# A change to a kernel

A Trainium2 kernel in Tile. Each change is traced through the code before it is run; then its result is given, and at the end why.

## The reference

~~~python
import numpy as np
def setup_inputs():
    batch, m, k, n = 16, 512, 1024, 768
    return {
        "x": np.random.randn(batch, m, k).astype(np.float32),
        "weight": np.random.randn(k, n).astype(np.float32),
        "sub_value": np.random.randn(batch, m, n).astype(np.float32),
    }
def reference(x: np.ndarray, weight: np.ndarray, sub_value: np.ndarray) -> np.ndarray:
    return (np.matmul(x, weight) - sub_value).astype(np.float32)
import numpy as _np_drawn
_drawn = setup_inputs
def setup_inputs():
    _np_drawn.random.seed(147538502)
    return _drawn()
~~~

## The kernel

This version passes the check below.

~~~python
from contextlib import ExitStack
import concourse.bass as bass
import concourse.tile as tile
from concourse import bass_utils, mybir
from concourse._compat import with_exitstack
from concourse.ordered_engine_set import OrderedEngineSet
P = 128
Q = 32
F32 = mybir.dt.float32
F16 = mybir.dt.float16
SEGMENTS = [(at, 8) for at in range(0, 64, 8)]
NX, NSO = 16, 32
N16, NXT, NPT, NPO = 4, 4, 2, 3
N16P, NXTP = 2, 1
TA = 2
CA = 2
LEAD_DVE = 7
LEAD_TURN = 5
EARLY = 4
PER = 6
HEAD = 3
ON_DVE = frozenset(range(10, 60, 6))
HEAD_SLOT = None
LOOP = (4, 6, 10)
TRANSFERS = [
    ('x', 0, 1), ('w', 0, 1), ('x', 1, 1), ('w', 1, 1), ('x', 2, 1), ('w', 2, 1),
    ('x', 3, 2), ('w', 3, 1), ('s', 0, 1), ('x', 5, 3), ('s', 1, 3), ('x', 8, 4),
    ('s', 4, 4), ('x', 12, 4), ('s', 8, 8), ('x', 16, 2), ('x', 18, 6), ('s', 16, 8),
    ('x', 24, 8), ('o', 0, 8), ('s', 24, 8), ('x', 32, 8), ('s', 32, 8), ('x', 40, 8),
    ('o', 8, 8), ('o', 16, 8), ('s', 40, 8), ('x', 48, 8), ('s', 48, 8), ('x', 56, 7), ('p', 63, 1),
    ('o', 24, 8), ('o', 32, 8), ('s', 56, 8), ('o', 40, 8), ('o', 48, 8), ('o', 56, 5),
    ('o', 61, 2), ('o', 63, 1),
]
PARTS = (120, 125), (0, 120), (125, 128)
class Queue:
    def __init__(self, nc, engine):
        self.nc, self.engine, self.ops, self.seen = nc, engine, [], {}
    def add(self, make, waits=(), then=None, always=False):
        need = []
        for sem, value in waits:
            if value > 0 and (always or self.seen.get(sem.name, 0) < value):
                self.seen[sem.name] = value
                need.append((sem, value))
        self.ops.append((make, need, then))
    def emit(self, ops, value=lambda sem, v: v, after=lambda sem: None):
        for make, need, then in ops:
            for sem, v in need[:-1]:
                self.engine.wait_ge(sem, value(sem, v))
                after(sem)
            ins = make()
            if need:
                sem, v = need[-1]
                ins.wait_op(sem, value(sem, v), "sem-ge")
                after(sem)
            if then:
                ins.then_inc(*then)
    def emit_loop(self, bodies):
        first, second = bodies[0], bodies[1]
        sems, firsts, steps = {}, {}, {}
        for one in bodies:
            assert [[s.name for s, _ in n] for _, n, _ in one] == [[s.name for s, _ in n] for _, n, _ in first]
        for make, need, then in first:
            for sem, v in need:
                sems[sem.name] = sem
                firsts.setdefault(sem.name, []).append(v)
        later = {}
        for make, need, then in second:
            for sem, v in need:
                later.setdefault(sem.name, []).append(v)
        grow = {s: later[s][0] - firsts[s][0] for s in firsts}
        for n, one in enumerate(bodies):
            at = {s: iter(v) for s, v in firsts.items()}
            for _, need, _ in one:
                for sem, v in need:
                    assert v == next(at[sem.name]) + n * grow[sem.name]
        for s, v in firsts.items():
            steps[s] = [b - a for a, b in zip(v, v[1:] + [v[0] + grow[s]])]
        regs = {s: self.engine.alloc_register(f"at_{s}") for s in sems}
        for s, r in regs.items():
            self.engine.reg_mov(r, firsts[s][0])
        left = {s: iter(v) for s, v in steps.items()}
        def after(sem):
            step = next(left[sem.name])
            if step:
                self.engine.reg_add(regs[sem.name], regs[sem.name], step)
        with self.nc.Fori(0, len(bodies), engines=OrderedEngineSet([self.engine.engine]), head_slot=HEAD_SLOT):
            self.emit(first, value=lambda sem, v: regs[sem.name], after=after)
@with_exitstack
def kernel_body(
    ctx: ExitStack,
    tc: tile.TileContext,
    x: bass.AP,
    weight: bass.AP,
    sub_value: bass.AP,
    out: bass.AP,
):
    nc = tc.nc
    x_flat = x.flatten_outer_dims()
    sub_flat = sub_value.flatten_outer_dims()
    out_flat = out.flatten_outer_dims()
    M_TOT, K = x_flat.shape
    _, N = weight.shape
    n_mt = M_TOT // P
    NS = N // 2
    KW = K // 2
    n_c = KW // P
    def view(flat, at, n):
        first, size = next(one for one in SEGMENTS if one[0] <= at < sum(one))
        assert at + n <= first + size
        rows = flat[first * P : (first + size) * P].rearrange("(p j) c -> p j c", p=P, j=size)
        return rows[:, at - first : at - first + n]
    w_c = weight.rearrange("(c p r) n -> c p r n", p=P, r=2)
    section = ctx.enter_context(ExitStack())
    section.enter_context(tc.tile_critical(no_gpsimd_drain=True))
    def sbuf(name, shape, dtype):
        return ctx.enter_context(nc.sbuf_tensor(name, shape, dtype)).ap()
    def psum(name, shape, dtype):
        return ctx.enter_context(nc.psum_tensor(name, shape, dtype)).ap()
    ident = sbuf("ident", [P, P], F32)
    ones = sbuf("ones", [P, Q], F32)
    along = sbuf("along", [P, Q], F32)
    across = sbuf("across", [P, Q], F32)
    w_sb = sbuf("w_sb", [P, n_c, 2, N], F16)
    x_ring = sbuf("x_ring", [P, NX, K], F32)
    so_ring = sbuf("so_ring", [P, NSO, N], F32)
    x16_b = sbuf("x16_b", [P, N16, K], F16)
    xt_b = sbuf("xt_b", [P, NXT, K], F16)
    x16p_b = sbuf("x16p_b", [P, N16P, 2, K], F16)
    xtp_b = sbuf("xtp_b", [P, NXTP, 2, K], F16)
    idle_w = sbuf("idle_w", [P, P], F16)
    stub = sbuf("stub", [P, 2], F16)
    mark = sbuf("mark", [P, 1], F32)
    idle_x = sbuf("idle_x", [P, 512], F16)
    pt_b = psum("pt_b", [P, NPT, K], F16)
    po_b = psum("po_b", [P, NPO, 2, 512], F32)
    counter = {}
    for name in ("ident", "idle", "w", "cast", "evac", "pair", "turn", "mul", "finish"):
        counter[name] = tc.alloc_semaphore(name)
    so_far = dict.fromkeys(counter, 0)
    def count(name):
        so_far[name] += 1
        return (counter[name], 1)
    sp, pe = Queue(nc, nc.sync), Queue(nc, nc.tensor)
    act, dve, pool = Queue(nc, nc.scalar), Queue(nc, nc.vector), Queue(nc, nc.gpsimd)
    pool.add(lambda: nc.gpsimd.memset(idle_w, 0.0), then=count("idle"))
    pool.add(lambda: nc.gpsimd.memset(idle_x, 0.0), then=count("idle"))
    dve.add(lambda: nc.vector.memset(ones, 1.0), then=count("ident"))
    dve.add(lambda: nc.vector.memset(ident, 0.0), then=count("ident"))
    dve.add(lambda: nc.vector.tensor_tensor_scan(
        out=along, data0=ones, data1=ones, initial=0.0, op0=mybir.AluOpType.mult, op1=mybir.AluOpType.add,
    ), waits=[(counter["ident"], 1)], then=count("ident"))
    dve.add(lambda: nc.vector.transpose(across, along), waits=[(counter["ident"], 3)], then=count("ident"))
    for a in range(P // Q):
        here = slice(a * Q, (a + 1) * Q)
        dve.add(lambda here=here: nc.vector.tensor_tensor(
            out=ident[here, here], in0=along[here], in1=across[here], op=mybir.AluOpType.is_equal,
        ), waits=[(counter["ident"], 4)], then=count("ident"))
    made = so_far["ident"]
    ready = (counter["pair"], counter["evac"])
    def loaded_matmul(out, weights, moving, start, stop):
        with nc.discard():
            full = nc.tensor.matmul(out, weights, moving, start=start, stop=stop).ins
        return nc.tensor.add_instruction(mybir.InstMatmult(
            name=nc.get_next_instruction_name(), engine=full.engine, ins=list(full.ins), outs=list(full.outs),
            start_tensor_calc=full.start_tensor_calc, stop_tensor_calc=full.stop_tensor_calc,
            tile_size=full.tile_size, tile_position=full.tile_position, ldweights=False,
        ))
    landed = {}
    cast_at, evac_at, pair_at, turn_at, mul_at, finish_at, w_at = {}, {}, {}, {}, {}, {}, {}
    slot = {}
    used = dict.fromkeys(("x16", "xt", "x16p", "xtp", "pt", "po"), 0)
    holder = {}
    def take(pool_name, n, mi):
        b = used[pool_name] % n
        used[pool_name] += 1
        slot[pool_name, mi] = b
        before = holder.get((pool_name, b))
        holder[pool_name, b] = mi
        return b, before
    todo = list(TRANSFERS)
    done = {"w": set(), "x": set(), "s": set(), "o": set(), "cast": set(), "finish": set()}
    staged = {}
    lanes = []
    of_x, of_s, of_o = {}, {}, {}
    known = set()
    def lane(tag):
        for one in lanes:
            if one["tags"] <= known:
                break
        else:
            one = {"sem": tc.alloc_semaphore(f"lane{len(lanes)}"), "value": 0, "tags": set()}
            lanes.append(one)
        one["value"] += 16
        one["tags"].add(tag)
        return one["sem"], one["value"]
    def issue():
        nonlocal known
        while todo:
            kind, at, n = todo[0]
            span = set(range(at, at + n))
            old = {t - NX if kind == "x" else t - NSO for t in span}
            need, by = {
                "w": (set(), "o"),
                "x": ({t for t in old if t >= 0}, "cast"),
                "p": ({at - NX}, "cast"),
                "s": ({t for t in old if t >= 0}, "o"),
                "o": (span, "finish"),
            }[kind]
            if not need <= done[by]:
                return
            todo.pop(0)
            done["x" if kind == "p" else kind] |= span
            if kind == "p":
                here, there = x_ring[:, at % NX], view(x_flat, at, 1)[:, 0]
                waits, landed["x", at] = [(counter["cast"], cast_at[at - NX]), *landed["x", at - 1]], []
                for low, high in PARTS:
                    sem = tc.alloc_semaphore(f"part{low}")
                    pool.add(lambda low=low, high=high, here=here, there=there: nc.gpsimd.dma_start(
                        out=here[low:high], in_=there[low:high], max_dma_last_dim=2048,
                    ), waits, (sem, 16))
                    landed["x", at].append((sem, 16))
                continue
            if kind == "w":
                first = NSO - 2 * (n_c - at)
                st = so_ring[:, first : first + 2]
                sem, value = lane((kind, at))
                sp.add(lambda st=st, at=at: nc.sync.dma_start(out=st, in_=w_c[at]), then=(sem, 16))
                for r in range(2):
                    dve.add(
                        lambda at=at, r=r, st=st: nc.vector.tensor_copy(out=w_sb[:, at, r], in_=st[:, r]),
                        waits=[(sem, value)], then=count("w"),
                    )
                    staged[first + r] = so_far["w"]
                w_at[at] = so_far["w"]
                continue
            ring, size, flat = {
                "x": (x_ring, NX, x_flat), "s": (so_ring, NSO, sub_flat), "o": (so_ring, NSO, out_flat)
            }[kind]
            here = ring[:, at % size : at % size + n]
            there = view(flat, at, n)
            waits = []
            if kind == "x" and need:
                waits.append((counter["cast"], max(cast_at[t] for t in need)))
                last = max(need, key=lambda t: cast_at[t])
                known |= {tag for t, tag in of_x.items() if t in cast_at and cast_at[t] <= cast_at[last]}
            if kind == "s":
                for t in need:
                    waits += landed["o", t]
                    known.add(of_o[t])
                for t in span:
                    if t % NSO in staged:
                        waits.append((counter["w"], staged.pop(t % NSO)))
                        known |= {("w", c) for c in w_at if w_at[c] <= waits[-1][1]}
            if kind == "o":
                waits.append((counter["finish"], max(finish_at[t] for t in need)))
                known |= {of_s[t] for t in finish_at if finish_at[t] <= max(finish_at[u] for u in need)}
            sem, value = lane((kind, at))
            for t in span:
                landed[kind, t] = [(sem, value)]
                {"x": of_x, "s": of_s, "o": of_o}[kind][t] = (kind, at)
            if kind == "o":
                here, there = there, here
            sp.add(lambda here=here, there=there: nc.sync.dma_start(out=here, in_=there), waits, (sem, 16))
    def cast(mi):
        assert mi in done["x"]
        done["cast"].add(mi)
        x_in = x_ring[:, mi % NX]
        first = mi - mi % 2
        waits = list(landed["x", mi])
        if first in ON_DVE:
            if mi == first:
                b, before = take("x16p", N16P, mi)
                if before is not None:
                    waits.append((counter["pair"], pair_at[before]))
            to = x16p_b[:, slot["x16p", first], mi - first]
        else:
            b, before = take("x16", N16, mi)
            if before is not None:
                waits.append((counter["turn"], turn_at[before]))
            to = x16_b[:, b]
        act.add(lambda: nc.scalar.copy(out=to, in_=x_in), waits, count("cast"))
        cast_at[mi] = so_far["cast"]
        issue()
    def transposes(mi):
        def one(c):
            def f():
                waits = []
                if c == 0:
                    b, before = take("pt", NPT, mi)
                    waits.append((counter["cast"], cast_at[mi]))
                    if before is not None:
                        waits.append((counter["evac"], evac_at[before]))
                b = slot["pt", mi]
                words = pt_b[:, b].bitcast(F32)[:, c * P : (c + 1) * P]
                from_ = x16_b[:, slot["x16", mi]].bitcast(F32)[:, c * P : (c + 1) * P]
                last = c == n_c - 1
                pe.add(lambda: nc.tensor.transpose(words, from_, ident), waits, count("turn") if last else None)
                if last:
                    turn_at[mi] = so_far["turn"]
                    waits = [(counter["turn"], turn_at[mi])]
                    if mi - mi % 2 == EARLY:
                        if mi == EARLY:
                            take("xtp", NXTP, mi)
                        to = xtp_b[:, slot["xtp", EARLY], mi - EARLY]
                    else:
                        d, before = take("xt", NXT, mi)
                        if before is not None:
                            waits.append((counter["mul"], mul_at[before]))
                        to = xt_b[:, d]
                    act.add(lambda: nc.scalar.copy(out=to, in_=pt_b[:, b]), waits, count("evac"))
                    evac_at[mi] = so_far["evac"]
            return f
        return [one(c) for c in range(n_c)]
    def transposes_dve(mi):
        x16 = x16p_b[:, slot["x16p", mi]].bitcast(F32).rearrange("p j (c q) -> p (j c) q", c=n_c)
        blocks = [(a, b) for a in range(P // Q) for b in range(P // Q)]
        def one(n, a, b):
            def f():
                waits = []
                if n == 0:
                    d, before = take("xtp", NXTP, mi)
                    waits.append((counter["cast"], cast_at[mi + 1]))
                    if before is not None:
                        waits.append((counter["mul"], mul_at[before + 1]))
                xt = xtp_b[:, slot["xtp", mi]].bitcast(F32).rearrange("p j (c m) -> p (j c) m", c=n_c)
                last = n == len(blocks) - 1
                dve.add(lambda: nc.vector.transpose(
                    xt[b * Q : (b + 1) * Q, :, a * Q : (a + 1) * Q],
                    x16[a * Q : (a + 1) * Q, :, b * Q : (b + 1) * Q],
                ), waits, count("pair") if last else None)
                if last:
                    pair_at[mi] = so_far["pair"]
            return f
        return [one(n, a, b) for n, (a, b) in enumerate(blocks)]
    def matmuls(mi, c):
        first = mi - mi % 2
        on_dve = first in ON_DVE or first == EARLY
        waits = []
        if c == 0:
            b, before = take("po", NPO, mi)
            if on_dve:
                waits.append((counter["pair"], pair_at[first]))
            if not on_dve:
                waits.append((counter["evac"], evac_at[mi]))
            elif mi == first:
                waits.append((counter["evac"], evac_at[mi + 1 if mi == EARLY else mi - 1]))
            if before is not None:
                waits.append((counter["finish"], finish_at[before]))
        if mi < HEAD:
            waits.append((counter["w"], w_at[c]))
        xt = xtp_b[:, slot["xtp", first], mi - first] if on_dve else xt_b[:, slot["xt", mi]]
        po = po_b[:, slot["po", mi]]
        for r in range(2):
            weights = xt[:, 2 * P * c + r : 2 * P * (c + 1) : 2]
            pe.add(lambda weights=weights: nc.tensor.ldweights(weights, tile_position=(0, 0)), [w for w in waits if w[0] in ready])
            waits = [w for w in waits if w[0] not in ready]
            for h in range(2):
                last = c == n_c - 1 and r == 1 and h == 1
                pe.add(lambda r=r, h=h, weights=weights: loaded_matmul(
                    po[:, h, :NS],
                    weights,
                    w_sb[:, c, r, h * NS : (h + 1) * NS],
                    start=(c == 0 and r == 0),
                    stop=(c == n_c - 1 and r == 1),
                ), waits, count("mul") if last else None)
                waits = []
        if c == n_c - 1:
            mul_at[mi] = so_far["mul"]
    def finish(mi):
        assert mi in done["s"]
        done["finish"].add(mi)
        o = so_ring[:, mi % NSO].rearrange("p (h n) -> p h n", h=2)
        po = po_b[:, slot["po", mi]]
        dve.add(lambda: nc.vector.tensor_tensor(
            out=o, in0=po[:, :, :NS], in1=o, op=mybir.AluOpType.subtract
        ), [*landed["s", mi], (counter["mul"], mul_at[mi])], count("finish"))
        finish_at[mi] = so_far["finish"]
        issue()
    issue()
    def idle(n):
        pe.add(lambda: nc.tensor.ldweights(idle_w, tile_position=(0, 0)), [(counter["idle"], 2)])
        for _ in range(n):
            pe.add(lambda: loaded_matmul(po_b[:, NPO - 1, 0], idle_w, idle_x, start=True, stop=True))
    def lead(mi):
        return LEAD_DVE if mi - mi % 2 in ON_DVE else TA + CA
    def transpose_tile(mi):
        for f in transposes(mi):
            f()
    idle(13)
    cast(0)
    pe.add(lambda: loaded_matmul(po_b[:, NPO - 1, 0], idle_w, idle_x, start=True, stop=True), [(counter["ident"], made)])
    transpose_tile(0)
    idle(5)
    matmuls(0, 0)
    cast(1)
    transpose_tile(1)
    idle(4)
    matmuls(0, 1)
    matmuls(1, 0)
    matmuls(1, 1)
    cast(2)
    transpose_tile(2)
    idle(3)
    matmuls(0, 2)
    matmuls(1, 2)
    for c in range(3):
        matmuls(2, c)
    cast(3)
    transpose_tile(3)
    for mi in range(HEAD):
        matmuls(mi, 3)
        finish(mi)
    cast(HEAD + 1)
    transpose_tile(HEAD + 1)
    ahead = HEAD + TA
    if EARLY is not None:
        cast(HEAD + 2)
        tr = transposes(HEAD + 2)
        for c in range(n_c):
            matmuls(HEAD, c)
            for f in tr[2 * c : 2 * c + 2] if c < 2 else []:
                f()
        finish(HEAD)
        ahead += 1
    if EARLY is not None:
        pool.add(lambda: nc.gpsimd.memset(mark, 0.0), [(counter["evac"], evac_at[EARLY + 1])], count("pair"))
        pair_at[EARLY] = so_far["pair"]
    for mi in range(ahead, n_mt):
        if mi - lead(mi) <= HEAD:
            cast(mi)
    waiting = []
    marks = {}
    for mi in range(HEAD + (EARLY is not None), n_mt):
        marks[mi] = len(pe.ops)
        if LOOP and mi >= LOOP[0] and (mi - LOOP[0]) % LOOP[1] == 0 and mi <= LOOP[0] + LOOP[1] * LOOP[2]:
            pe.seen.clear()
        t = mi + TA
        tr = transposes(t) if ahead <= t < n_mt and t - t % 2 not in ON_DVE else []
        for c in range(n_c):
            matmuls(mi, c)
            if tr:
                tr[c]()
        for t in range(max(mi, ahead), n_mt + 2 * (EARLY is not None)):
            if t - (lead(t) if t < n_mt else LEAD_DVE) == mi:
                cast(t) if t < n_mt else act.add(
                    lambda t=t: nc.scalar.copy(out=stub[:, t - n_mt : t - n_mt + 1], in_=ident[:, :1]), [(counter["ident"], made)], count("cast")
                )
        finish(mi)
        if mi + LEAD_TURN in ON_DVE:
            waiting += transposes_dve(mi + LEAD_TURN)
        for f in waiting[:PER]:
            f()
        del waiting[:PER]
    assert not todo
    marks[n_mt] = len(pe.ops)
    for q in (sp, pool, act, dve):
        q.emit(q.ops)
    first, size, times = LOOP
    pe.emit(pe.ops[: marks[first]])
    ends = [marks[first + size * n] for n in range(times + 1)]
    pe.emit_loop([pe.ops[a:b] for a, b in zip(ends, ends[1:])])
    pe.emit(pe.ops[ends[-1] :])
    left = [one for one in lanes if not one["tags"] <= known]
    last = next(one for one in left if of_o[n_mt - 1] in one["tags"])
    for one in left:
        if one is not last:
            nc.sync.wait_ge(one["sem"], one["value"])
    section.close()
    with tc.tile_critical(sync_engine=mybir.EngineType.SP, no_gpsimd_drain=True):
        nc.sync.wait_ge(last["sem"], last["value"])
_INS = ['x', 'weight', 'sub_value']
_OUTS = [((16, 512, 768), 'float32')]
def kernel(**inputs):
    import numpy as _np
    import concourse.bacc as _bacc
    import concourse.tile as _tile
    from concourse import mybir as _mybir
    from concourse.bass_utils import run_bass_kernel_spmd as _run
    nc = _bacc.Bacc("TRN2", target_bir_lowering=False, num_devices=1)
    arrays, args = {}, []
    for name in _INS:
        a = _np.ascontiguousarray(inputs[name])
        if a.dtype.kind in "iu":
            a = a.astype(_np.int64)
        arrays[f"in_{name}_dram"] = a
        args.append(nc.dram_tensor(f"in_{name}_dram", a.shape, _mybir.dt.from_np(a.dtype), kind="ExternalInput").ap())
    for i, (shape, dtype) in enumerate(_OUTS):
        dt = _mybir.dt.from_np(_np.dtype(dtype))
        args.append(nc.dram_tensor(f"out_{i}_dram", shape, dt, kind="ExternalOutput").ap())
    with _tile.TileContext(nc) as tc:
        kernel_body(tc, *args)
    r = _run(nc, [arrays], core_ids=[0])
    got = tuple(r.results[0][f"out_{i}_dram"] for i in range(len(_OUTS)))
    return got[0]
~~~

## The check

Each version is built for the chip and then run in the instruction-level simulator with its race detector on. The run must end, and the outputs must be finite and agree with the reference within bounds. A version can fail by a data race, a semaphore race, a deadlock, NaN or inf, wrong values, a read of memory that it has not written, or a refusal by the build. The simulator fills memory that was never written with NaN and refuses most reads of bytes that still belong to an earlier tile. Tile gives a tile its slot at its first write; tiles of one tag take their slots in the order in which the code first writes them, while other ready work may be reordered; a deadlock over slots is found when the kernel is built. The race detector takes semaphore waits and drains, with what follows from them, as order. Queue order serves between TensorE's matmuls and transposes, except in the row-tile case below; on another engine it does not order a compute instruction's write after an earlier compute instruction's read, whatever the distance. It also counts as data races, when nothing orders them, two engines on one PSUM bank and 32-partition quadrant, reads included; two matmuls from different row tiles of one tiling mode into one bank and quadrant; and two Pool instructions in which different Q7 cores both read or both write the same 16 partitions, the cores being counted from each operand's start partition. A wait on an engine's compute instruction covers its earlier compute instructions. Most reads of SBUF or PSUM bytes last written under another tensor's name are refused, padding included.

## Change 1, to the kernel above

~~~diff
--- before.py
+++ after.py
@@ -26,12 +26,12 @@
     ('x', 0, 1), ('w', 0, 1), ('x', 1, 1), ('w', 1, 1), ('x', 2, 1), ('w', 2, 1),
     ('x', 3, 2), ('w', 3, 1), ('s', 0, 1), ('x', 5, 3), ('s', 1, 3), ('x', 8, 4),
     ('s', 4, 4), ('x', 12, 4), ('s', 8, 8), ('x', 16, 2), ('x', 18, 6), ('s', 16, 8),
-    ('x', 24, 8), ('o', 0, 8), ('s', 24, 8), ('x', 32, 8), ('s', 32, 8), ('x', 40, 8),
-    ('o', 8, 8), ('o', 16, 8), ('s', 40, 8), ('x', 48, 8), ('s', 48, 8), ('x', 56, 7), ('p', 63, 1),
+    ('x', 24, 8), ('o', 0, 8), ('s', 24, 8), ('x', 32, 6), ('p', 38, 2), ('s', 32, 8), ('x', 40, 8),
+    ('o', 8, 8), ('o', 16, 8), ('s', 40, 8), ('x', 48, 8), ('s', 48, 8), ('x', 56, 6), ('p', 62, 2),
     ('o', 24, 8), ('o', 32, 8), ('s', 56, 8), ('o', 40, 8), ('o', 48, 8), ('o', 56, 5),
     ('o', 61, 2), ('o', 63, 1),
 ]
-PARTS = (120, 125), (0, 120), (125, 128)
+PARTS = [(j, low, low + 15) for j in range(2) for low in range(0, 120, 15)] + [(j, 120, 128) for j in range(2)]
 class Queue:
     def __init__(self, nc, engine):
         self.nc, self.engine, self.ops, self.seen = nc, engine, [], {}
@@ -202,7 +202,7 @@
             need, by = {
                 "w": (set(), "o"),
                 "x": ({t for t in old if t >= 0}, "cast"),
-                "p": ({at - NX}, "cast"),
+                "p": (old, "cast"),
                 "s": ({t for t in old if t >= 0}, "o"),
                 "o": (span, "finish"),
             }[kind]
@@ -211,14 +211,18 @@
             todo.pop(0)
             done["x" if kind == "p" else kind] |= span
             if kind == "p":
-                here, there = x_ring[:, at % NX], view(x_flat, at, 1)[:, 0]
-                waits, landed["x", at] = [(counter["cast"], cast_at[at - NX]), *landed["x", at - 1]], []
-                for low, high in PARTS:
-                    sem = tc.alloc_semaphore(f"part{low}")
-                    pool.add(lambda low=low, high=high, here=here, there=there: nc.gpsimd.dma_start(
-                        out=here[low:high], in_=there[low:high], max_dma_last_dim=2048,
+                here, there = x_ring[:, at % NX : at % NX + n], view(x_flat, at, n)
+                waits = [(counter["cast"], max(cast_at[t] for t in old))]
+                if at > NSO + 8:
+                    waits += landed["x", at - 1]
+                for t in span:
+                    landed["x", t] = []
+                for k, (j, low, high) in enumerate(PARTS):
+                    sem = tc.alloc_semaphore(f"part{at}_{k}")
+                    pool.add(lambda j=j, low=low, high=high, here=here, there=there: nc.gpsimd.dma_start(
+                        out=here[low:high, j], in_=there[low:high, j], max_dma_last_dim=2048,
                     ), waits, (sem, 16))
-                    landed["x", at].append((sem, 16))
+                    landed["x", at + j].append((sem, 16))
                 continue
             if kind == "w":
                 first = NSO - 2 * (n_c - at)
~~~

### Trace

1. The diff, hunk by hunk.
 - `TRANSFERS`: x tiles 38 and 39 leave the SP load `('x', 32, 8)`, now `('x', 32, 6)`, and become `('p', 38, 2)`. Tile 62 leaves `('x', 56, 7)`, and `('p', 62, 2)` replaces `('p', 63, 1)`. Ring slots touched: 6, 7 and 14, 15 of `x_ring`.
 - `PARTS`: 18 triples (j, low, high).
 - `need` for "p": `old` instead of `{at - NX}`.
 - The "p" branch: two-tile views, waits from `old`, an extra landed wait only if `at > NSO + 8`, 18 semaphores per transfer, and landed lists for each tile.

2. Shapes and coverage. For j=0, `range(0, 120, 15)` gives 0-15, ..., 105-120, and then 120-128 is added, so all 128 partitions are covered in 9 parts; the same holds for j=1. `view(x_flat, 38, 2)` lies in segment (32, 8), since 40 <= 40. `view(x_flat, 62, 2)` lies in (56, 8), since 64 <= 64. The slices `here[low:high, j]` and `there[low:high, j]` are both [15 or 8, 1024] F32. Source and destination dtypes agree, and the partition comes from dim 0. No shape problem appears here.

3. Semaphores. 36 part semaphores replace 3, beside 9 counters and a modest number of lanes. The Trainium skill's overview gives 256 per core, so the count leaves room. Each part semaphore takes one DMA's 16 and is waited at 16, so no two increments mix. `cast(38)` takes the list with j=0 and `cast(39)` the list with j=1, because parts append to `landed["x", at + j]`.

4. What `old` holds for a "p". The line is `old = {t - NX if kind == "x" else t - NSO for t in span}`. With kind "p" the condition is false, so NSO = 32 is subtracted. For 38 and 39, `old` = {6, 7}. The slots are 38 % 16 = 6 and 39 % 16 = 7, whose previous tenants are 22 and 23. For 62 and 63, `old` = {30, 31}, while the tenants of slots 14 and 15 are 46 and 47. Question: does some other line supply the missing order?

5. Cast numbers, by hand. Casts 0 to 5 count 1 to 6. The loop before the main one casts 6, 7 and 10 (10 - 7 = 3 <= HEAD), giving counts 7, 8 and 9. The main loop then gives:
 - mi=4: 8 is 10, 11 is 11.
 - mi=5: 9 is 12.
 - mi=8: 12 is 13.
 - mi=9: 13 is 14, 16 is 15.
 - mi=10: 14 is 16, 17 is 17.
 - mi=11: 15 is 18.
 - mi=14: 18 is 19.
 - mi=15: 19 is 20, 22 is 21.
 - mi=16: 20 is 22, 23 is 23.
 - mi=17: 21 is 24.
 So `waits = [(counter["cast"], max(cast_at[t] for t in old))]` is cast >= 8 for the transfer at 38. The tenants' reads are casts 21 and 23.

6. When the Pool reaches it. `('x', 32, 6)` needs casts 16 to 21 in Python, so the "p" is appended at `cast(21)`, but that is only emission time. The Pool queue at run time holds two idle memsets, the `mark` memset waiting for `evac_at[EARLY + 1]`, and then these DMAs. The evacuation of tile 5 and cast >= 8 are both met early. `if at > NSO + 8` is 38 > 40, false, so no landed wait is added. SP's wait for cast 24 before `('x', 32, 6)` is in SP's queue and does not bind the Pool.

7. Who else touches slots 6 and 7? `('x', 18, 6)` writes slots 2 to 7 from SP, with need {2..7}, so it waits for cast >= 8 as well. The Pool DMAs for 38 and 39 wait for the same value. Nothing orders one write after the other: the Pool never waits on that SP load's lane, and SP never waits on a part semaphore. The DMA page of the Trainium skill states that DMAs are ordered by completion semaphores, not by queue or engine. So two DMA writes to the same SBUF bytes are unordered.

8. The read. `act.add(lambda: nc.scalar.copy(out=to, in_=x_in), ...)` for tile 22 reads slot 6 at cast 21, after only its own SP load has landed. The Pool write of tile 38 to slot 6 has no wait for cast 21. Tile 23 in slot 7 at cast 23 stands the same. The write can land before, during or after these reads. If it lands before the SP load, tile 38's data is lost as well.

9. The second "p". At 62, 62 > 40 holds, so `waits += landed["x", at - 1]` adds the landing of `('x', 56, 6)`. That load waited on SP for the maximum of `cast_at` over 40..45. Tile 45 has lead 4 and is cast at mi=41. Tiles 46 and 47 have lead 7 and are cast at mi=39 and mi=40, before it on the same Act queue. A wait on an engine's compute instruction covers its earlier compute instructions, so the landing of 61 implies that 46 and 47 have been read. This transfer is ordered in spite of the wrong `old`; only the one at 38 is bare.

10. Remaining places.
 - `('x', 48, 8)` overwrites slots 0 to 7 after casts 32..39, and casts 38 and 39 wait for all their parts, so that reuse is ordered.
 - `of_x` lacks 38, 39, 62 and 63, but parts own private semaphores, so lane reuse is untouched.
 - PE ops carry no new waits, so the equality asserts in `emit_loop` see the same structure.
 - No cycle arises, because the new wait is weaker than the required one, and `assert not todo` still holds: {6, 7} and {30, 31} are in `done["cast"]` in time.

11. Weighing. No build refusal or hang is visible. The missing order on `x_ring` slots 6 and 7 exists on every schedule, both as write against write and as write against the Act read. Wrong values could follow from the same fault, but the race detector meets it as unordered accesses. The forecast is a data race between the Pool loads of tiles 38 and 39 and the SP load or Act casts of tiles 22 and 23.

Verdict before the run: it fails with a data race (chance of passing: 3 in 100).

### Result

The version failed with a data race.

~~~text
RaceCondition: Single-core race (core 0)
WRITE(x_ring) without proper synchronization with prior op WRITE(x_ring) that updates lane2 to 32, but this WRITE only waited on lane2 >= 16. Both are SDMA packets (numbered per (queue, engine) ring, over the whole run, in the order their producers registered them): prior is packets on HWDGE queue of SP (qSPDynamicHW) engines 0,1,2,3,4,5,6,7,8,9,10,11,12,13,14,15 (#16 on engine 0); current is packets on SWDGE queue 0 (qPoolDynamic) engines 0,1,2,3,4,5,6,7,8,9,10,11,12,13,14 (#0 on engine 0): different DMA queues, and nothing but a waited semaphore orders packets across queues. Remedy: wait the [cut]
Prior Instruction I-73 :  SP DMACopy wait:S[cast]>=8 out=[dt.float32@x_ring_set+2048:[[16384, 128], [1, 6144]]] in=[dt.float32@in_x_dram_set+2099200:[[8192, 128], [1, 6144]]] queue=qSPDynamicHW mode=Copy oob_is_err=True cce_op=AluOpType.bypass single_packet=False ant_dge_precooked=True  update:S[lane2]+=16
Current Instruction I-105 :  PL DMACopy wait:S[cast]>=8 out=[dt.float32@x_ring_set+6144:[[16384, 15], [512, 2], [1, 512]]] in=[dt.float32@in_x_dram_set+4200448:[[8192, 15], [512, 2], [1, 512]]] queue=qPoolDynamic mode=Copy oob_is_err=True cce_op=AluOpType.bypass single_packet=False ant_dge_precooked=False  update:S[part38_0]+=16
~~~

## Why change 1 failed

Another version passed the same check. Against the failing version:

~~~diff
--- before.py
+++ after.py
@@ -198,7 +198,7 @@
         while todo:
             kind, at, n = todo[0]
             span = set(range(at, at + n))
-            old = {t - NX if kind == "x" else t - NSO for t in span}
+            old = {t - NX if kind in "xp" else t - NSO for t in span}
             need, by = {
                 "w": (set(), "o"),
                 "x": ({t for t in old if t >= 0}, "cast"),
~~~

The deciding line is `old = {t - NX if kind == "x" else t - NSO for t in span}`. The change makes "p" use `old`, but a "p" fills `x_ring`, which has NX = 16 slots, so subtracting NSO = 32 names the wrong tenants. For tiles 38 and 39 it gives {6, 7} instead of {22, 23}. The wait becomes cast >= 8, and `if at > NSO + 8` (38 > 40) adds nothing.

I-73 is `('x', 18, 6)`. It also waits for cast >= 8 and writes elements 2048 to 8191 of each row, slots 2 to 7. I-105 writes from 6144 = 6 * 1024, slot 6. Cast >= 8 implies only lane2 >= 16, while I-73 raises lane2 to 32. So two DMA writes to the same bytes are unordered, as the message says.

The earlier kernel was protected by `{at - NX}` and `cast_at[at - NX]`. The repair's `kind in "xp"` yields {22, 23} and cast >= 23. Those casts waited for the SP load and cover its landing and both reads, so this is a cure.

A chip would be harmed too: the Trainium skill's DMA page says only the completion semaphore orders DMAs, so tile 38's data could be overwritten by tile 22's, or read in its place (not run).

The trace in hindsight. The forecast was right. Step 4 found the wrong subtraction, and step 7 named the very pair in the message, the SP load of slots 2 to 7 against the Pool load. The message confirms the cast >= 8 on both. Recounted: casts 22 and 23 count 21 and 23, cast 21 counts 24, and the parts number 2 * 18 = 36.

Step 8's second race, the Pool write against the Act casts of tiles 22 and 23, is real in the code but not in the printed message; the passing version closes it by waiting for cast >= 23. Step 9's claim that the transfer at 62 was ordered anyway holds in the code, and the message does not test it.

To carry over. When a new kind of transfer is moved onto a shared helper such as `old`, compute the helper's value for that kind and check that it subtracts the depth of the ring actually written. Then check that the resulting wait covers both the previous load and the last read of each slot.
